# A change to a kernel

A Trainium2 kernel in raw Bass. Each change is traced through the code before it is run; then its result is given, and at the end why.

## The inputs

From the reference program:

~~~python
D_MODEL = 2048
BATCH = 1
SEQ = 512
DEPTH = 1
DEC_BATCH = 8
DEC_SEQ = 8
PAST_LEN = 4096
PAGE_SIZE = 128
HEAD_DIM = 128
N_Q_HEADS = 8
N_KV_HEADS = 2
ATTN_W = N_Q_HEADS * HEAD_DIM
KV_W = N_KV_HEADS * HEAD_DIM
LRU_W = D_MODEL // 2
N_LRU_BLOCKS = 8
LRU_BLOCK = LRU_W // N_LRU_BLOCKS
CONV_W = 4
LRU_C = 8.0
MIX_W = ATTN_W + LRU_W
IN_W = ATTN_W + 2 * KV_W + 2 * LRU_W
D_FF = 4 * D_MODEL
WINDOW = 128
ATTN_BLOCK = WINDOW
N_BUCKETS = 32
MAX_DISTANCE = 128
N_META = 16
EPS = 1e-6
kernel_name = "hymba_griffin_swa_sink_hybrid_step"
_drawn_inputs = setup_inputs
def setup_inputs(seed: int = 0) -> dict:
    key = jax.random.key(seed)
    ks = jax.random.split(key, 32)
    f32 = jnp.float32
    def nrm(k, shape, scale):
        return jax.random.normal(k, shape, f32) * scale
    kv_buf = min(WINDOW, PAST_LEN)
    u = jax.random.uniform(ks[15], (DEPTH, LRU_W), f32, 0.9, 0.999)
    a0 = u ** (1.0 / LRU_C)
    lru_lambda = jnp.log(a0) - jnp.log1p(-a0)
    return {
        "x_prompt": nrm(ks[0], (BATCH, SEQ, D_MODEL), 1.0),
        "x_sample": nrm(ks[1], (DEC_BATCH, DEC_SEQ, D_MODEL), 1.0),
        "cache_k_win": nrm(ks[2], (DEPTH, DEC_BATCH, kv_buf, N_KV_HEADS, HEAD_DIM), 1.0),
        "cache_v_win": nrm(ks[3], (DEPTH, DEC_BATCH, kv_buf, N_KV_HEADS, HEAD_DIM), 1.0),
        "state_conv": nrm(ks[4], (DEPTH, DEC_BATCH, CONV_W - 1, LRU_W), 1.0),
        "state_lru": nrm(ks[5], (DEPTH, DEC_BATCH, LRU_W), 0.5),
        "meta_tokens": nrm(ks[6], (N_META, D_MODEL), 1.0),
        "norm_mix_g": 1.0 + nrm(ks[7], (DEPTH, D_MODEL), 0.02),
        "w_in": nrm(ks[8], (DEPTH, D_MODEL, IN_W), D_MODEL ** -0.5),
        "conv_w": nrm(ks[9], (DEPTH, CONV_W, LRU_W), CONV_W ** -0.5),
        "conv_b": nrm(ks[10], (DEPTH, LRU_W), 0.01),
        "w_gate_a": nrm(ks[11], (DEPTH, N_LRU_BLOCKS, LRU_BLOCK, LRU_BLOCK), LRU_BLOCK ** -0.5),
        "b_gate_a": nrm(ks[12], (DEPTH, LRU_W), 0.01),
        "w_gate_x": nrm(ks[13], (DEPTH, N_LRU_BLOCKS, LRU_BLOCK, LRU_BLOCK), LRU_BLOCK ** -0.5),
        "b_gate_x": nrm(ks[14], (DEPTH, LRU_W), 0.01),
        "lru_lambda": lru_lambda,
        "attn_sinks": nrm(ks[16], (DEPTH, N_Q_HEADS), 1.0),
        "rel_bias": nrm(ks[17], (N_BUCKETS, N_Q_HEADS), 0.5),
        "attn_out_g": 1.0 + nrm(ks[18], (DEPTH, ATTN_W), 0.02),
        "rec_out_g": 1.0 + nrm(ks[19], (DEPTH, LRU_W), 0.02),
        "w_out": nrm(ks[20], (DEPTH, MIX_W, D_MODEL), MIX_W ** -0.5),
        "norm_mlp_g": 1.0 + nrm(ks[21], (DEPTH, D_MODEL), 0.02),
        "w_up": nrm(ks[22], (DEPTH, D_MODEL, D_FF), D_MODEL ** -0.5),
        "w_down": nrm(ks[23], (DEPTH, D_FF, D_MODEL), D_FF ** -0.5),
        "final_norm_g": 1.0 + nrm(ks[24], (D_MODEL,), 0.02),
    }
def setup_inputs(seed=0):
    import zlib
    import numpy as np
    out = dict(_drawn_inputs(seed))
    spreads = {}
    factors = {'b_gate_a': 24.069,
     'b_gate_x': 8.0,
     'attn_sinks': 8.0,
     'attn_out_g': 72.186,
     'rec_out_g': 68.452,
     'norm_mlp_g': 13.315,
     'final_norm_g': 22.616}
    for name, (base, spread) in spreads.items():
        noise = np.random.default_rng([zlib.crc32(name.encode()), seed]).standard_normal(out[name].shape)
        drawn = base * np.exp(spread * noise) if base else spread * noise
        out[name] = __import__('jax').numpy.asarray(drawn.astype(out[name].dtype))
    for name, factor in factors.items():
        out[name] = (out[name] * factor).astype(out[name].dtype)
    return out
~~~

## The kernel

This version passes the check below. Parts that the changes do not touch are left out, as marked.

~~~python
from contextlib import ExitStack
import numpy as np
import concourse.bass as bass
from concourse import mybir
F32 = mybir.dt.float32
F32R = mybir.dt.float32r
ALU = mybir.AluOpType
ACT = mybir.ActivationFunctionType
AX = mybir.AxisListType
P = 128
D_MODEL = 2048
SEQ = 512
META = 16
DEC_B = 8
DEC_T = 8
HEADS = 8
KV = 2
GQ = HEADS // KV
WINDOW = 128
LRU_W = 1024
NB = LRU_W // P
CONV_W = 4
HIST = CONV_W - 1
D_FF = 4 * D_MODEL
BUCKETS = 32
EPS = 1e-6
TP = META + SEQ
TS = DEC_B * DEC_T
T = TP + TS
HALF = T // 2
TA = T - META
HA = TA // 2
KT = D_MODEL // P
BANK = 512
SEQ_S = HIST + DEC_T
CONV_IN = HIST + TP + DEC_B * SEQ_S
LT = CONV_IN - HIST
LH = LT // 2
# ... lines 39 to 44 stand in the diff
SLABS_QKV = (HEADS + 2 * KV) * 2
SLABS_IN = SLABS_REC + SLABS_QKV
SLABS_OUT = KT * 2
S_OUT = SLABS_IN
SLABS = SLABS_IN + SLABS_OUT
G_OUT = 2 * NB + HEADS + 2 * KV
G_MLP = G_OUT + 2 * KT
NORM_X, NORM_ALL = (0, T), (META, TA)
NORM_HALF = [(0, HA), (HA, HA)]
SCALE = 128 ** -0.5
MASKED = -1e30
GY = 384
GYR = 16
GELU_C = float(np.sqrt(2.0 / np.pi))
GELU_K = 0.044715 ** 0.5
_COLS = [("g_mix", KT), ("conv_w", CONV_W * NB), ("conv_b", NB), ("b_a", NB), ("b_x", NB), ("lam", NB),
         ("g_att", HEADS), ("g_rec", NB), ("g_mlp", KT), ("g_fin", KT), ("sink_p", HEADS), ("sink_s", KV),
         ("h0", NB * DEC_B * HIST), ("hist", (NB + 1) * DEC_B * HIST)]
COL = {}
_at = 0
for _n, _w in _COLS:
# ... lines 66 to 71 stand in the diff
UP = D_FF // (2 * P)
DEPTH = KT // 2
DOWN = UP + DEPTH - 1
TILES2 = UP + DOWN
QSLOTS = DEPTH + 1
HW = HA
CW = 4 * HW
def window(v):
    if v < UP:
        return list(range(DEPTH))
    t = v - UP
    return list(range(max(0, t - DEPTH + 1), min(t + 1, UP)))
UP_SLOT = [8, 0, 1, 5, 2, 3, 4, 6]
EARLY = 4
TURN = 4
def quad_at(v, j):
    return UP_SLOT[j] if v < UP else (DEPTH - 1 + j) % QSLOTS
def quad_number(v, j):
    return j if v < UP else DEPTH + j
SUMMED = range(1, DEPTH + 1)
def diffs_before(n):
    return 3 * (n - sum(DEPTH + j < n for j in SUMMED))
FIN_BANKS = [(3, 1), (7, 5)]
X_OPERAND = [0, 1, 2, 5, 4, 3, 6]
SEEDED = [1, 2, 5, 6]
W_FREED = [5, 6, 7, 3]
W_AT = [0]
for _v in range(TILES2):
# ... lines 100 to 104 left out
for _v in range(TILES2):
# ... lines 106 to 108 left out
    elif _t > UP:
# ... lines 110 to 126 left out
        self.eng, self.sem, self.base, self.k = eng, sem, 0, 0
# ... lines 128 to 135 left out
def hymba_layer(nc, weights, x_t, params, consts, rel_bias, onehot, gy_mask, w_gates, cache_kt, cache_v,
# ... lines 137 to 158 left out
    blocks_at = region(6 * SLAB * 4)
    t2_at = region(SLAB * 4)
    pairs_at = region(3 * 2 * SLAB * 4)
# ... lines 162 to 168 left out
    ring_at = blocks_at + 3 * SLAB * 4
    w_raw = sb("w_raw", [RAW, SLAB], F32, ring_at)
    ring_at += RAW * SLAB * 4
    w_hi = [sb(f"w_hi{i}", [SLAB_K, P], F32R, ring_at + SLAB * 4 * o) for i, o in enumerate((2, 1, 5, 6))]
    w_lo = [sb(f"w_lo{i}", [SLAB_K, P], F32R, ring_at + SLAB * 4 * o) for i, o in enumerate((3, 4, 0, 7))]
    par = small("par", [NPAR])
# ... lines 175 to 185 left out
    blk = sb("blk", [6, SLAB], F32, blocks_at)
    w_t2 = sb("w_t2", [SLAB], F32, t2_at)
    w_pair = sb("w_pair", [3, 2, SLAB_K, P], F32R, pairs_at)
# ... lines 189 to 222 left out
    x_raw = sb("x_raw", [KT, T], F32, reg_x)
# ... lines 224 to 233 left out
    hs = sb("hs", [LT], F32, reg_x + 8 * LB)
    kv = sb("kv", [2 * KV, T], F32, reg_x + (KT - 2 * KV) * TILE)
    at = reg_x
    v_tok = sb("v_tok", [6, KV, P], F32, at)
    bias_s = sb("bias_s", [2, KV, P + TS], F32, at + 6144)
    q_s = sb("q_s", [KV, 2 * P], F32, at + 6144 + 3072)
    bias_p = sb("bias_p", [HEADS, 2 * P], F32, at + 6144 + 3072 + 2048)
    assert 19456 + 8192 <= (KT - 2 * KV) * TILE and 9 * LB <= (KT - 2 * KV) * TILE
    rec = sb("rec", [NB, T], F32, reg_h)
    q = sb("q", [HEADS, T], F32, reg_h + NB * TILE)
    ck = sb("ck", [DEC_B, KV, P], F32, reg_a)
    cv = sb("cv", [DEC_B, KV, P], F32, reg_a + 8192)
    probs = [sb("probs0", [GQ, 2 * P], F32, at + 19456), sb("probs1", [GQ, 2 * P], F32, at + 19456 + 4096),
             sb("probs2", [GQ, 2 * P], F32, reg_a + 8 * TILE)]
    probs_t = sb("probs_t", [2, GQ, P], F32, reg_a + 8 * TILE + 4096)
    assert 16384 <= 8 * TILE
    half_out = sb("half_out", [T], F32, stage_at)
    oneh = sb("oneh", [GY], F32, reg_h + NB * TILE)
    relb = sb("relb", [HEADS], F32, reg_h + NB * TILE + 4 * GY)
    gym = sb("gym", [GY], F32, reg_h + NB * TILE + 4 * GY + 32)
    gy = sb("gy", [GY], F32, reg_h + NB * TILE + 8 * GY + 32)
    ps = ctx.enter_context(nc.psum_tensor("ps", [P, 8, BANK], F32))
    def sem(name):
        return ctx.enter_context(nc.semaphore(name))
    raw_landed = [sem(f"raw_landed{i}") for i in range(RAW)]
    x_landed = [sem(f"x_landed{i}") for i in range(8)]
    h_landed = [sem(f"h_landed{i}") for i in range(4)]
    par_landed = sem("par_landed")
# ... lines 262 to 267 stand in the diff
    hi_ready = sem("hi_ready")
    lo_ready = sem("lo_ready")
    slab_used = sem("slab_used")
    group_out = sem("group_out")
    xhi_ready = sem("xhi_ready")
    xlo_ready = sem("xlo_ready")
    rec_lo_ready = sem("rec_lo_ready")
    x_squared = sem("x_squared")
    x_added = sem("x_added")
    sums_ready = sem("sums_ready")
    root_ready = sem("root_ready")
    var_ready = sem("var_ready")
    diag_ready = sem("diag_ready")
    spread_ready = sem("spread_ready")
    sp_atanh = sem("sp_atanh")
    rb_ready = sem("rb_ready")
    gy_ps_ready = sem("gy_ps_ready")
    gy_ready = sem("gy_ready")
    sp_exp = sem("sp_exp")
    sp_ready = sem("sp_ready")
    hist_ready = sem("hist_ready")
    pads_ready = sem("pads_ready")
    tap0_ready = sem("tap0_ready")
    conv_ready = sem("conv_ready")
    xr_kept = sem("xr_kept")
    gates_ready = sem("gates_ready")
    g_squared = sem("g_squared")
    g_poly = sem("g_poly")
# ... lines 296 to 357 left out
    def col(name, i=0, n=1):
        a = COL[name][0]
        return par[:, a + i:a + i + n]
    def dcol(name, i):
        return par[:, bass.ds(i + COL[name][0], 1)]
# ... lines 363 to 394 left out
        return quad_in[:, 0, :, :] if EARLY < n < DEPTH and n % 2 else diff[:, :, :]
    def quad_formed(v):
        if v == UP - 12:
            return DEPTH
        if UP <= v < 2 * UP - 1:
            return DEPTH + v - UP + 1
        return None
    def upper_formed(v):
        if v == UP - 12:
            return DEPTH
        if UP + 2 <= v < 2 * UP - 1:
            return DEPTH + v - UP + 1
        return None
    def diff_formed(v):
        if v == UP - 1:
            return DEPTH + 1
        return None if v == UP else quad_formed(v)
    def blk_wait(eng, v, b):
        eng.wait_ge(blk_landed[(4 * v + b) % 6], 16 * ((4 * v + b) // 6 + 1))
    block = ctx.enter_context(nc.Block())
    @block.sync
    def _(sp):
        def raw_load(i, slot, wait):
            if wait:
                sp.wait_ge(hi_ready, i * RAW + (slot - 1))
                sp.wait_ge(lo_ready, i * RAW + (slot - 1))
            sp.dma_start(w_raw[:, slot, :], weights_v[i, slot]).then_inc(raw_landed[slot], 16)
        weights_v = weights.rearrange("(i j) p n -> i j p n", j=RAW)
# ... lines 423 to 439 stand in the diff
        x_load(7)
        sp.dma_start(gate_w[:, :, :], w_gates[0]).then_inc(gate_landed, 16)
        with sp.Fori(2, SLABS // RAW) as i:
            for j in range(RAW):
                raw_load(i, j, True)
        def w_load(v, b):
            if v >= TILES2:
                return
            g = 4 * v + b
            if g >= 6:
                vo, bo = divmod(g - 6, 4)
                sp.wait_ge(wl_ready, 7 * vo + W_FREED[bo])
            elif g == 3:
                sp.wait_ge(hi_ready, SLABS)
                sp.wait_ge(lo_ready, SLABS)
            elif g == 5:
                sp.wait_ge(slab_used, SLABS)
            n = P * P * len(window(v))
            at = W_AT[v] + b * n
            sp.dma_start(w_block(v, b), w_mlp[at:at + n].rearrange("(p n) -> p n", p=P)).then_inc(blk_landed[g % 6], 16)
        def home_flat(v):
            return home(v).rearrange("p b n -> p (b n)")
        def store_hid(v):
            sp.wait_ge(hid_squared, v + 1)
            sp.dma_start(hid_dram[v], home_flat(v)).then_inc(home_stored[HOME[v]], 16)
        def store_sum(v):
            sp.wait_ge(evac, EV[v + 1])
# ... lines 467 to 562 left out
    def _(pe):
        def products(slot, k, buf, kk, first, last, meta=False):
            c0, width = (0, HALF) if meta else (META, HA)
            wh, wl = w_hi[slot][:, k, :], w_lo[slot][:, k, :]
            for part, (w, lo) in enumerate(((wh, 0), (wh, 1), (wl, 0))):
                for half in range(2):
                    ins = nc.tensor.matmul(ps[:, 2 * buf + half, 0:width], w,
                                           act_tile(lo, kk)[:, c0 + half * width:c0 + (half + 1) * width],
                                           start=first and part == 0, stop=last and part == 2)
            return ins
        def slab(s, slot, buf, k0, first, last, ready=None, meta=False):
            pe.wait_ge(hi_ready, s + 1)
            pe.wait_ge(lo_ready, s + 1)
            for k in range(SLAB_K):
                if ready is not None:
                    ready(k)
                ins = products(slot, k, buf, k0 + k, first and k == 0, last and k == SLAB_K - 1, meta)
            ins.then_inc(slab_used, 1)
        def group(g, s, slot, buf, meta=False):
            pe.wait_ge(group_out, g - 1)
            slab(s, slot, buf, 0, True, False, meta=meta)
            slab(s + 1, slot + 1, buf, 8, False, True, meta=meta)
        def token_sums(*parts, cols=NORM_ALL, bank=7):
            for t, c in enumerate(norm_blocks(cols)[0]):
                for j, part in enumerate(parts):
                    ins = nc.tensor.matmul(ps[:, bank, BANK - 8 + t:BANK - 7 + t], part[:, c:c + P], ones[:, 0:1],
                                           start=j == 0, stop=j == len(parts) - 1)
            ins.then_inc(sums_ready, 1)
        def spread(n, width=TA, bank=5):
            pe.wait_ge(diag_ready, n + 1)
            for i, c in enumerate(range(0, width, BANK)):
                w = min(BANK, width - c)
                ins = nc.tensor.matmul(ps[:, bank + i, 0:w], ones, diag[:, c:c + w], start=True, stop=True)
            ins.then_inc(spread_ready, 1)
        def spread_half(src, bank):
            nc.tensor.matmul(ps[:, bank, 0:HW], ones, src, start=True, stop=True).then_inc(spread_ready, 1)
        def xready(k):
            pe.wait_ge(xhi_ready, k + 1)
            pe.wait_ge(xlo_ready, k + 1)
        def gates(n):
            pe.wait_ge(conv_ready, n + 1)
            pe.wait_ge(gate_landed, (n + 1) * 16)
            for gi in range(2):
                for half in range(2):
# ... lines 607 to 613 stand in the diff
                token_sums(acc, cols=NORM_X)
            xready(k)
            if k == KT - 6:
                pe.wait_ge(rel_landed, 48)
                nc.tensor.matmul(ps[0:HEADS, 4, 0:GY], relb[0:BUCKETS, :], oneh[0:BUCKETS, :],
                                 start=True, stop=True).then_inc(gy_ps_ready, 1)
            for b in range(2):
                s = k // SLAB_K * 2 + b
# ... lines 622 to 627 stand in the diff
        spread(0, T)
        pe.wait_ge(group_out, 1)
        slab(4, 0, 0, 0, True, False, meta=True)
        pe.wait_ge(rb_ready, 1)
        pe.wait_ge(gy_ready, 1)
        gates(0)
        slab(5, 1, 0, 8, False, True, meta=True)
        group(3, 6, 2, 1)
        gates(1)
        with pe.Fori(2, NB) as n:
            group(n * 2, n * 4, 0, 0, meta=True)
            group(n * 2 + 1, n * 4 + 2, 2, 1)
            gates(n)
        with pe.Fori(0, KV) as j:
            group(j * 2 + 2 * NB, j * 4 + SLABS_REC, 0, 0, meta=True)
            group(j * 2 + 2 * NB + 1, j * 4 + SLABS_REC + 2, 2, 1, meta=True)
        g0, s0 = 2 * NB + 2 * KV, SLABS_REC + 4 * KV
        pe.wait_ge(group_out, g0 - 1)
        slab(s0, 0, 0, 0, True, False)
        pe.wait_ge(rec_added, NB)
        token_sums(acc)
        pe.wait_ge(group_out, 2 * NB + 2 * KV)
        pe.wait_ge(tanh_x, NB)
        for b in range(SEQ // P):
            for g in range(KV):
                i = b * KV + g
                nc.tensor.transpose(ps[:, 4 + i // 4, (i % 4) * P:(i % 4 + 1) * P],
                                    kv[:, KV + g, META + b * P:META + (b + 1) * P], ident)
# ... lines 656 to 763 left out
        def bank_free(v, i):
# ... lines 765 to 767 left out
            elif v >= UP and i in SEEDED:
                pe.wait_ge(seeded, 4 * (v - UP) + SEEDED.index(i) + 1)
            elif i == 0:
                pe.wait_ge(s1_ready, v)
            elif i == 2:
# ... lines 773 to 832 left out
                ins = nc.tensor.matmul(ps[:, 7, at:at + 1], src[:, c:c + P], ones[:, 0:1], start=opens and t == 0, stop=True,
                                       skip_group_check=True)
            return ins
        pe.wait_ge(fin_squared, 8)
        column_sums(fin_last[:, 0, :], 0, True)
        pe.wait_ge(fin_summed, 1)
        column_sums(fin_sum[:, 0, :], 0)
        column_sums(fin_sum[:, 1, :], 1)
        pe.wait_ge(fin_squared, 9)
        column_sums(fin_last[:, 2, :], 1)
        pe.wait_ge(fin_squared, 10)
        column_sums(fin_last[:, 3, :], 1)
        pe.wait_ge(fin_squared, 11)
        column_sums(fin_last[:, 1, :], 0).then_inc(sums_ready, 1)
        for half in (1, 0):
            pe.wait_ge(diag_ready, 6 - half)
            for bank in FIN_BANKS[half]:
                spread_half(fin_diag[:, half, :], bank)
    @block.scalar
    def _(act):
        def w_high(s, slot, free=True):
            act.wait_ge(raw_landed[slot % RAW], s * 8 + (16 - 8 * (slot % RAW)))
            if free:
                act.wait_ge(slab_used, s - (RING - 1))
            nc.scalar.activation(w_hi[slot][:, :, :], w_raw[:, slot % RAW, :].rearrange("p (k n) -> p k n", k=SLAB_K),
                                 ACT.Copy).then_inc(hi_ready, 1)
        def root(n, blocks=5, at=nrm):
            act.wait_ge(var_ready, n + 1)
# ... lines 861 to 867 stand in the diff
        def square_x(k):
            if k >= 3:
# ... lines 870 to 876 stand in the diff
            if k == KT - 1:
                square_x(k)
# ... lines 879 to 887 stand in the diff
        act.wait_ge(gy_ready, 1)
        act.dma_start(gy_dram.ap(), gy[0:HEADS, :].rearrange("h (o y) -> h o y", o=1).to_broadcast([HEADS, GYR, GY]))\
            .then_inc(gy_stored, 16)
        def tap0(n):
            act.wait_ge(group_out, n * 2 + 1)
            act.wait_ge(hist_ready, n + 1)
            nc.scalar.activation(xc[:, :], xp[:, 0:LT], ACT.Identity, bias=dcol("conv_b", n),
                                 scale=dcol("conv_w", n)).then_inc(tap0_ready, 1)
        def square_rec(n):
            act.wait_ge(rec_ready, n + 1)
            if not isinstance(n, int):
                act.wait_ge(rec_added, n)
            nc.scalar.activation(sq[:, 0, META:T], live_at(rec_f, n), ACT.Square).then_inc(rec_squared, 1)
        def gelu_and_gates(n):
            act.wait_ge(group_out, n * 2 + 2)
            nc.scalar.activation(gel_t[:, :], gel[:, :], ACT.Square, scale=GELU_K).then_inc(g_squared, 1)
            act.wait_ge(g_poly, n + 1)
            nc.scalar.activation(gel_t[:, :], gel_t[:, :], ACT.Tanh, scale=GELU_C).then_inc(g_tanh, 1)
        def gates(n):
            act.wait_ge(gates_ready, n + 1)
            if isinstance(n, int):
                act.wait_ge(sp_ready, 1)
            nc.scalar.activation(t_a[:, :].rearrange("p (h n) -> p h n", h=2), ps[:, 4:6, 0:LH], ACT.Tanh,
                                 bias=half_b[:, 0, bass.ds(n, 1)], scale=0.5).then_inc(tanh_a, 1)
            nc.scalar.activation(t_x[:, :].rearrange("p (h n) -> p h n", h=2), ps[:, 6:8, 0:LH], ACT.Tanh,
                                 bias=half_b[:, 1, bass.ds(n, 1)], scale=0.5).then_inc(tanh_x, 1)
            act.wait_ge(tanh_a, n + 1)
            nc.scalar.activation(t_a[:, :], t_a[:, :], ACT.Tanh, bias=sp2[:, bass.ds(n, 1)],
# ... lines 916 to 918 left out
        def rec_block(n):
            def high(i):
                w_high(n * 4 + i, i % RING)
# ... lines 922 to 943 left out
        for i in range(8):
            w_high(SLABS_REC + 4 + i, i % RING)
# ... lines 946 to 960 left out
        nc.scalar.activation(v_tok[:, 1:5, :, :].rearrange("p b g d -> p (b g d)").rearrange("p (c n) -> p c n", c=2),
                             ps[:, 4:6, :], ACT.Copy).then_inc(v_copied, 1)
        nc.scalar.activation(v_tok[0:META, 0, :, :], ps[0:META, 6, 0:KV * P].rearrange("p (g d) -> p g d", g=KV),
                             ACT.Copy).then_inc(v_copied, 1)
        nc.scalar.activation(v_tok[0:TS, 5, :, :], ps[0:TS, 7, 0:KV * P].rearrange("p (g d) -> p g d", g=KV),
                             ACT.Copy).then_inc(v_copied, 1)
# ... lines 967 to 969 left out
        with act.Fori(SLABS_REC // 4 + KV, SLABS_IN // 4 - 1) as j:
            for i in range(4):
                w_high(j * 4 + 4 + i, i)
# ... lines 973 to 988 left out
        def pt_copy(u):
# ... lines 990 to 993 left out
            if kind == "prompt" and i > 0:
                nc.scalar.activation(probs_t[:, :, :, :], ps[:, 0:2, :].rearrange("p c (h n) -> p c h n", h=GQ),
                                     ACT.Copy).then_inc(pt_copied, 1)
            elif kind == "prompt":
                nc.scalar.activation(probs_t[0:META, 0, :, :], ps[0:META, 0, :].rearrange("p (h n) -> p h n", h=GQ),
                                     ACT.Copy).then_inc(act_step, 1)
                nc.scalar.activation(probs_t[:, 1, :, :], ps[:, 1, :].rearrange("p (h n) -> p h n", h=GQ),
                                     ACT.Copy).then_inc(pt_copied, 1)
            else:
                nc.scalar.activation(probs_t[:, 0, 0, :], ps[:, 0, 0:P], ACT.Copy).then_inc(act_step, 1)
                nc.scalar.activation(probs_t[0:TS, 1, 0, :], ps[0:TS, 1, 0:P], ACT.Copy).then_inc(pt_copied, 1)
        def out(u):
            kind, i, g = UNITS[u]
            act.wait_ge(o_ready, u + 1)
            if kind == "prompt":
                nc.scalar.activation(q[:, g * GQ:(g + 1) * GQ, META + i * P:META + (i + 1) * P],
                              ps[:, 2 + u % 2, 0:GQ * P].rearrange("p (h n) -> p h n", h=GQ), ACT.Copy).then_inc(o_copied, 1)
            else:
                c0 = TP + 32 * i
                nc.scalar.activation(q[:, g * GQ:(g + 1) * GQ, c0:c0 + 32].rearrange("p h (b t) -> p b h t", b=4),
                              ps[:, 2 + u % 2, 0:P].rearrange("p (b h t) -> p b h t", b=4, h=GQ), ACT.Copy).then_inc(o_copied, 1)
        w_high(SLABS_IN, 0)
        w_high(SLABS_IN + 1, 1)
        exps(0)
        w_high(SLABS_IN + 2, 2)
        exps(1)
        w_high(SLABS_IN + 3, 3)
# ... lines 1021 to 1023 left out
        for u in range(NU + 1):
            if 2 <= u < NU:
                exps(u)
            if u < NB:
                nc.scalar.activation(act_tile(0, 8 + u)[:, META:T], rec[:, u, META:T], ACT.Copy).then_inc(xhi_ready, 1)
# ... lines 1029 to 1039 left out
        x_v = x_t.rearrange("(k p) t -> p k t", p=P)
        for i in range(4):
            act.dma_start(h_res[:, 4 * i:4 * i + 4, :], x_v[:, 4 * i:4 * i + 4, META:T]).then_inc(h_landed[i], 16)
        act.wait_ge(o_copied, NU)
        for k in range(HEADS):
            nc.scalar.activation(act_tile(0, k)[:, META:T], q[:, k, META:T], ACT.Copy, scale=col("g_att", k)).then_inc(xhi_ready, 1)
# ... lines 1046 to 1059 left out
        def gain_h(n):
# ... lines 1061 to 1063 left out
            nc.scalar.activation(quad_src(n)[:, 0:4:3, :], halves(h_tile(2 * n)), ACT.Copy,
                                 scale=col("g_mlp", 2 * n)).then_inc(u_ready, 1)
            nc.scalar.activation(quad_src(n)[:, 1:3, :], halves(h_tile(2 * n + 1)), ACT.Copy,
                                 scale=col("g_mlp", 2 * n + 1)).then_inc(u_ready, 1)
        def gain_a21(n):
            if n == DEPTH - 1:
                act.wait_ge(diff_ready, 3 * EARLY + 1)
            nc.scalar.activation(part[:, (n - EARLY) % 3, :], h_tile(2 * n)[:, HW:TA], ACT.Copy, scale=col("g_mlp", 2 * n))\
                .then_inc(a21_ready, 1)
        def gain_psum(n):
            act.wait_ge(quad_lo, n)
            act.wait_ge(diff_ready, 3 * n)
            nc.scalar.activation(ps[:, 4, 0:HW], h_tile(2 * n)[:, 0:HW], ACT.Copy, scale=col("g_mlp", 2 * n))\
                .then_inc(u_ready, 1)
            nc.scalar.activation(ps[:, 5:7, 0:HW], halves(h_tile(2 * n + 1)), ACT.Copy, scale=col("g_mlp", 2 * n + 1))\
                .then_inc(u_ready, 1)
        def quad_high(n):
# ... lines 1081 to 1087 left out
            elif n < DEPTH:
# ... lines 1089 to 1095 left out
            else:
# ... lines 1097 to 1099 left out
                elif n <= DEPTH + 2:
# ... lines 1101 to 1103 left out
            if EARLY <= n < DEPTH:
                nc.scalar.activation(quad[:, quad_slot(n), 0, 0, :], h_tile(2 * n)[:, 0:HW], ACT.Copy,
                                     scale=col("g_mlp", 2 * n))
                nc.scalar.activation(quad[:, quad_slot(n), 0, 1:3, :], halves(h_tile(2 * n + 1)), ACT.Copy,
                                     scale=col("g_mlp", 2 * n + 1)).then_inc(quad_hi, 1)
                return
            nc.scalar.activation(quad[:, quad_slot(n), 0, 0:3, :], quad_src(n)[:, 0:3, :], ACT.Copy).then_inc(quad_hi, 1)
        def diff_high(n):
# ... lines 1112 to 1115 left out
            nc.scalar.activation(quad[:, quad_slot(n), 0, 3:7, :], diff_buf(n), ACT.Copy).then_inc(diff_hi, 1)
        def w_round(v, i):
# ... lines 1118 to 1128 left out
            nc.scalar.activation(w_half(v, i, 0), w_operand(v, i), ACT.Copy).then_inc(wh_ready, 1)
        def seed(v, i):
# ... lines 1131 to 1137 left out
            nc.scalar.activation(ps[:, i, 0:HW], home(v)[:, {1: 0, 2: 3, 5: 2, 6: 1}[i], :], ACT.Copy,
                                 scale=1.0 if i in (1, 2) else -1.0).then_inc(seeded, 1)
        def unit(v):
# ... lines 1141 to 1145 left out
            nc.scalar.activation(part[:, 0, :], ps[:, 0, 0:HW], ACT.Copy).then_inc(s1_ready, 1)
# ... lines 1147 to 1161 left out
            nc.scalar.activation(part[:, 1, :], ps[:, 2, 0:HW], ACT.Copy).then_inc(p4_ready, 1)
# ... lines 1163 to 1182 left out
        for b in range(3):
            w_high(S_OUT + 4 + b, b)
        square_h(0, 0)
        w_high(S_OUT + 7, 3)
# ... lines 1187 to 1191 left out
        with act.Fori(1, KT // 2 - TURN // 2) as j:
            for b in range(2):
                w_high(j * 4 + S_OUT + 4 + 2 * b, 2 * b)
                w_high(j * 4 + S_OUT + 5 + 2 * b, 2 * b + 1)
# ... lines 1196 to 1199 left out
        for i in range(SLABS_OUT - TURN, SLABS_OUT):
            w_high(S_OUT + i, i % RING)
# ... lines 1202 to 1240 left out
        def gain_fin(f):
# ... lines 1242 to 1244 left out
            nc.scalar.activation(home(v)[:, 0:4:3, :], home(v)[:, 0:4:3, :], ACT.Copy, scale=col("g_fin", 2 * p))\
                .then_inc(fin_scaled, 1)
            nc.scalar.activation(home(v)[:, 1:3, :], home(v)[:, 1:3, :], ACT.Copy, scale=col("g_fin", 2 * p + 1))\
# ... lines 1248 to 1256 left out
        root(4, 6, nrm_b)
        gain_fin(6)
        for half in (1, 0):
            act.wait_ge(spread_ready, 9 - 2 * half)
            nc.scalar.activation(fin_rb[:, half, :], ps[:, FIN_BANKS[half][1], 0:HW], ACT.Copy).then_inc(fin_rb_ready, 1)
    @block.gpsimd
    def _(pool):
        step = Steps(pool, pool_step)
        def w_low(s, slot, free=True):
            pool.wait_ge(raw_landed[slot % RAW], s * 8 + (16 - 8 * (slot % RAW)))
            pool.wait_ge(hi_ready, s + 1)
            if free:
                pool.wait_ge(slab_used, s - (RING - 1))
            nc.gpsimd.tensor_tensor(w_lo[slot][:, :, :], w_raw[:, slot % RAW, :].rearrange("p (k n) -> p k n", k=SLAB_K),
                                    w_hi[slot][:, :, :].bitcast(F32), ALU.subtract).then_inc(lo_ready, 1)
        g = nc.gpsimd
        def history(n):
            a = COL["hist"][0]
            nc.gpsimd.tensor_copy(sample(xp, S0)[:, :, 0:HIST],
                                  par[:, bass.ds(n * (DEC_B * HIST) + a, DEC_B * HIST)].rearrange(
                                      "p (b t) -> p b t", b=DEC_B)).then_inc(hist_ready, 1)
        pool.wait_ge(sp_atanh, 1)
        pool.wait_ge(x_added, KT - 3)
        for d in (15, 13, 11, 9, 7, 5, 3, 1):
            step(g.tensor_tensor(spt[:, 0, :], spt[:, 0, :], spt[:, 3, :], ALU.mult))
            step(g.tensor_scalar(spt[:, 0, :], spt[:, 0, :], 1.0 / d, None, ALU.add))
        step(g.tensor_tensor(spt[:, 0, :], spt[:, 0, :], spt[:, 1, :], ALU.mult))
        step(g.tensor_scalar(spt[:, 0, :], spt[:, 0, :], 4.0, None, ALU.mult))
# ... lines 1285 to 1291 stand in the diff
        a = COL["hist"][0]
        nc.gpsimd.tensor_copy(sample(xp, S0)[:, :, 0:HIST],
                              par[:, a:a + DEC_B * HIST].rearrange("p (b t) -> p b t", b=DEC_B)).then_inc(hist_ready, 1)
        def kept(n):
            pool.wait_ge(conv_ready, n + 1)
            nc.gpsimd.tensor_copy(conv_f[:, bass.ds(n * 9 * HIST, HIST)], xp[:, TP:TP + HIST]).then_inc(pool_step, 1)
            nc.gpsimd.tensor_copy(conv_f[:, bass.ds(n * 9 * HIST + HIST, DEC_B * HIST)].rearrange("p (b t) -> p b t", b=DEC_B),
                                  sample(xp, S0)[:, :, DEC_T:SEQ_S]).then_inc(xr_kept, 1)
            pool.wait_ge(xr_kept, n + 1)
        def add_rec(n, first):
            pool.wait_ge(rec_squared, n + 1)
            if first:
                pool.wait_ge(sums_ready, 1)
                nc.gpsimd.tensor_copy(acc[:, META:T], sq[:, 0, META:T]).then_inc(rec_added, 1)
            else:
                pool.wait_ge(rec_added, n)
                nc.gpsimd.tensor_tensor(acc[:, META:T], acc[:, META:T], sq[:, 0, META:T], ALU.add).then_inc(rec_added, 1)
        def rec_block(n, first):
            if not first:
                for i in (4, 5):
                    w_low(n * 4 + i, i % RING)
            kept(n)
            history(n + 1)
            for i in (6, 7):
                w_low(n * 4 + i, i % RING)
            add_rec(n, first)
        step.loop(step.k)
        pool_base = step.base
# ... lines 1320 to 1337 left out
        for u in range(NU):
            if u < NB:
                pool.wait_ge(xhi_ready, KT + u + 1)
                nc.gpsimd.tensor_tensor(act_tile(1, 8 + u)[:, META:T], rec[:, u, META:T], act_tile(0, 8 + u)[:, META:T].bitcast(F32),
                                        ALU.subtract).then_inc(rec_lo_ready, 1)
# ... lines 1343 to 1388 left out
    def _(dve):
# ... lines 1390 to 1417 left out
            v.tensor_copy(dst[:, c0:c0 + w], ps[:, bank, 0:w]).then_inc(rb_ready, 1)
            dve.wait_ge(rb_ready, n + 1)
        def rsqrt(n, features, dst, cols=NORM_ALL):
            diagonals(n, features, cols)
            spread_out(n, dst, cols)
        dve.wait_ge(par_landed, 16)
        step(v.tensor_scalar(spt[:, 2, :], col("lam", 0, NB), -1.0, None, ALU.mult))
        v.tensor_tensor(spt[:, 0, :], col("lam", 0, NB), spt[:, 2, :], ALU.min).then_inc(sp_exp, 1)
        v.tensor_scalar(half_b[:, 0, :], col("b_a", 0, NB), 0.5, None, ALU.mult).then_inc(dve_step, 1)
        v.tensor_scalar(half_b[:, 1, :], col("b_x", 0, NB), 0.5, None, ALU.mult).then_inc(dve_step, 1)
        step.k += 2
        dve.wait_ge(sp_exp, 2)
        step(v.tensor_scalar(spt[:, 3, :], spt[:, 1, :], 2.0, None, ALU.add))
        step(v.reciprocal(spt[:, 3, :], spt[:, 3, :]))
        step(v.memset(spt[:, 0, :], 1.0 / 17.0))
        step(v.tensor_scalar(spt[:, 2, :], spt[:, 2, :], 0.0, 2.0, ALU.max, ALU.mult))
        step(v.tensor_tensor(spt[:, 1, :], spt[:, 1, :], spt[:, 3, :], ALU.mult))
        v.tensor_tensor(spt[:, 3, :], spt[:, 1, :], spt[:, 1, :], ALU.mult).then_inc(sp_atanh, 1)
        def slab_low(s):
            dve.wait_ge(hi_ready, s + 1)
            v.tensor_tensor(w_lo[s][:, :, :], w_raw[:, s % RAW, :].rearrange("p (k n) -> p k n", k=SLAB_K),
                            w_hi[s][:, :, :].bitcast(F32), ALU.subtract).then_inc(lo_ready, 1)
        def x_low(k):
            dve.wait_ge(xhi_ready, k + 1)
            v.scalar_tensor_tensor(act_tile(1, k)[:, :], x_raw[:, k, :], col("g_mix", k), act_tile(0, k)[:, :].bitcast(F32),
                                   ALU.mult, ALU.subtract).then_inc(xlo_ready, 1)
        def add_x(k):
            dve.wait_ge(x_squared, k + 1)
# ... lines 1446 to 1455 stand in the diff
                x_low(k)
# ... lines 1457 to 1462 stand in the diff
        spread_out(0, rb, NORM_X)
        STEPS_REC = 18
        first_base = step.k
        def rec_block(n):
            step.loop(n * STEPS_REC + first_base)
            dve.wait_ge(slab_used, n * 4 + 2)
            dve.wait_ge(hist_ready, n + 1)
            v.tensor_tensor(xp[:, HIST:HIST + HALF], ps[:, 0, 0:HALF], rb[:, 0:HALF], ALU.mult).then_inc(dve_step, 1)
            v.tensor_tensor(xp[:, HIST + HALF:HIST + TP], ps[:, 1, 0:TP - HALF], rb[:, HALF:TP], ALU.mult)\
                .then_inc(dve_step, 1)
            step.k += 2
            v.tensor_tensor(sample(xp, S0)[:, :, HIST:SEQ_S],
                            ps[:, 1, TP - HALF:HALF].rearrange("p (b t) -> p b t", b=DEC_B),
                            rb[:, TP:T].rearrange("p (b t) -> p b t", b=DEC_B), ALU.mult).then_inc(group_out, 1)
            dve.wait_ge(group_out, n * 2 + 1)
            dve.wait_ge(tap0_ready, n + 1)
            for j in range(1, CONV_W):
                ins = v.scalar_tensor_tensor(xc[:, :], xp[:, j:j + LT], dcol("conv_w", n + j * NB), xc[:, :],
                                             ALU.mult, ALU.add)
                if j < CONV_W - 1:
                    step(ins)
            ins.then_inc(conv_ready, 1)
            dve.wait_ge(slab_used, n * 4 + 4)
            v.tensor_tensor(halves(gel[:, :]), acc_pair(1), live(rb), ALU.mult).then_inc(group_out, 1)
            dve.wait_ge(g_squared, n + 1)
            v.scalar_tensor_tensor(gel_t[:, :], gel_t[:, :], 1.0, gel[:, :], ALU.add, ALU.mult).then_inc(g_poly, 1)
            dve.wait_ge(g_tanh, n + 1)
# ... lines 1490 to 1502 left out
            step(v.tensor_copy(pads[1], par[:, bass.ds(n * (DEC_B * HIST) + COL["h0"][0], DEC_B * HIST)].rearrange(
# ... lines 1504 to 1543 left out
        def front(u):
# ... lines 1545 to 1566 left out
            v.tensor_tensor(st[:, 2, hs_], sink, st[:, 0, hs_], ALU.subtract).then_inc(negmax_ready, 1)
# ... lines 1568 to 1590 left out
        for k in range(HEADS):
            dve.wait_ge(xhi_ready, KT + NB + k + 1)
            v.scalar_tensor_tensor(act_tile(1, k)[:, META:T], q[:, k, META:T], col("g_att", k), act_tile(0, k)[:, META:T].bitcast(F32),
                                   ALU.mult, ALU.subtract).then_inc(xlo_ready, 1)
# ... lines 1595 to 1610 left out
        def quad_diff(n):
# ... lines 1612 to 1621 left out
            v.tensor_tensor(d[:, 0:2, :], a1122, a21.to_broadcast([P, 2, HW]), ALU.subtract).then_inc(diff_ready, 1)
            dve.wait_ge(diff_ready, diffs_before(n) + 1)
            v.scalar_tensor_tensor(d[:, 2, :], d[:, 1, :], -1.0, a11, ALU.mult, ALU.subtract).then_inc(diff_ready, 1)
            dve.wait_ge(diff_ready, diffs_before(n) + 2)
            v.scalar_tensor_tensor(d[:, 3, :], a12, -1.0, d[:, 2, :], ALU.mult, ALU.subtract).then_inc(diff_ready, 1)
        def quad_low(n):
            dve.wait_ge(quad_hi, n + 1)
            x = ps[:, 4:7, 0:HW] if EARLY <= n < DEPTH else quad_src(n)[:, 0:3, :]
            v.tensor_tensor(quad[:, quad_slot(n), 1, 0:3, :], x, quad[:, quad_slot(n), 0, 0:3, :].bitcast(F32), ALU.subtract)\
                .then_inc(quad_lo, 1)
        def diff_low(n):
            dve.wait_ge(diff_hi, n + 1)
            v.tensor_tensor(quad[:, quad_slot(n), 1, 3:7, :], diff_buf(n),
                            quad[:, quad_slot(n), 0, 3:7, :].bitcast(F32), ALU.subtract).then_inc(diff_lo, 1)
        def w_rest(u, i):
# ... lines 1637 to 1639 left out
            v.tensor_tensor(w_half(u, i, 1), w_operand(u, i), w_half(u, i, 0).bitcast(F32), ALU.subtract).then_inc(wl_ready, 1)
# ... lines 1641 to 1656 left out
        def hid_sums(j):
# ... lines 1658 to 1664 left out
            v.tensor_tensor(diff[:, 0:2, :], c[:, 0:3:2, :], c[:, 3:4, :].to_broadcast([P, 2, HW]), ALU.subtract)\
                .then_inc(s_summed, 1)
            dve.wait_ge(s_summed, 3 * k + 1)
            v.scalar_tensor_tensor(diff[:, 2, :], diff[:, 1, :], -1.0, c[:, 0, :], ALU.mult, ALU.subtract).then_inc(s_summed, 1)
            dve.wait_ge(s_summed, 3 * k + 2)
            v.scalar_tensor_tensor(diff[:, 3, :], c[:, 1, :], -1.0, diff[:, 2, :], ALU.mult, ALU.subtract).then_inc(s_summed, 1)
# ... lines 1671 to 1681 left out
        def unit(u):
# ... lines 1683 to 1714 left out
            v.scalar_tensor_tensor(part[:, 3, :], bank[4], -1.0, part[:, 2, :], ALU.mult, ALU.subtract).then_inc(evac, 1)
            dve.wait_ge(p4_ready, u + 1)
            v.tensor_tensor(c[:, 3, :], part[:, 1, :], bank[4], ALU.subtract).then_inc(evac, 1)
# ... lines 1718 to 1726 left out
            v.tensor_tensor(c[:, 2, :], part[:, 3, :], bank[5], ALU.subtract).then_inc(evac, 1)
            w_sum(u + 1, 1)
            w_rest(u + 1, 1)
            if EVACS[u] == 7:
                dve.wait_ge(evac, EV[u] + 5)
                v.tensor_tensor(c[:, 3, :], c[:, 3, :], c[:, 2, :], ALU.subtract).then_inc(evac, 1)
# ... lines 1733 to 1735 left out
            v.tensor_tensor(c[:, 1, :], part[:, 3, :], bank[6], ALU.subtract).then_inc(evac, 1)
# ... lines 1737 to 1861 left out
_IN = ["weights", "x_t", "params", "consts", "rel_bias", "onehot", "gy_mask", "w_gates", "cache_kt", "cache_v",
# ... lines 1863 to 1865 left out
def kernel(x_prompt, x_sample, cache_k_win, cache_v_win, state_conv, state_lru, meta_tokens, norm_mix_g, w_in, conv_w,
# ... lines 1867 to 1875 left out
    def slab_rows(t, ks, m):
        return t[ks, m].transpose(1, 0, 2).reshape(1, P, SLAB)
# ... lines 1878 to 1913 left out
    parts = {"g_mix": per_channel(norm_mix_g), "conv_w": per_channel(A(conv_w)[0]), "conv_b": per_channel(conv_b),
             "b_a": per_channel(b_gate_a), "b_x": per_channel(b_gate_x), "lam": per_channel(lru_lambda),
             "g_att": per_channel(attn_out_g), "g_rec": per_channel(rec_out_g), "g_mlp": per_channel(norm_mlp_g),
             "g_fin": per_channel(A(final_norm_g)[None]), "sink_p": np.broadcast_to(sinks, (P, HEADS)),
             "sink_s": sink_s, "h0": h0.reshape(P, -1), "hist": hist.reshape(P, -1)}
    params = c(np.concatenate([parts[n] for n, _ in _COLS], axis=1))
# ... lines 1920 to 1930 left out
    arrays = {
        "weights": weights, "x_t": x_t, "params": params, "consts": consts, "rel_bias": c(A(rel_bias)),
# ... lines 1933 to 1959 left out
~~~

## The check

Each version is built for the chip and then run in the instruction-level simulator with its race detector on. The run must end, and the outputs must be finite and agree with the reference within bounds. A version can fail by a data race, a semaphore race, a deadlock, NaN or inf, wrong values, a read of memory that it has not written, or a refusal by the build. The simulator fills memory that was never written with NaN and refuses most reads of bytes that still belong to an earlier tile.

## Change 1, to the kernel above

~~~diff
--- before.py
+++ after.py
@@ -39,6 +39,7 @@
 S0 = TP + HIST
 SLAB_K = 8
 SLAB = SLAB_K * P
+HEAD_K = SLAB_K // 2
 RING = 4
 RAW = 2
 SLABS_REC = 2 * NB * 2
@@ -66,6 +67,7 @@
     COL[_n] = (_at, _w)
     _at += _w
 NPAR = _at
+PAR_HEAD = COL["g_att"][0]
 UNITS = [("prompt", i, g) for g in range(KV) for i in range(SEQ // P)] + [("sample", i, g) for g in range(KV) for i in range(2)]
 NU = len(UNITS)
 NU_PROMPT = SEQ // P * KV
@@ -262,6 +264,9 @@
     con_landed = sem("con_landed")
     rel_landed = sem("rel_landed")
     gate_landed = sem("gate_landed")
+    head_landed = [sem("head_landed0"), sem("head_landed1")]
+    head_hi = sem("head_hi")
+    head_lo = sem("head_lo")
     cache_landed = sem("cache_landed")
     gy_stored = sem("gy_stored")
     bias_landed = sem("bias_landed")
@@ -423,17 +428,23 @@
         x_v = x_t.rearrange("(k p) t -> p k t", p=P)
         def x_load(i):
             sp.dma_start(x_raw[:, 2 * i:2 * i + 2, :], x_v[:, 2 * i:2 * i + 2, :]).then_inc(x_landed[i], 16)
-        sp.dma_start(par[:, :], params).then_inc(par_landed, 16)
-        raw_load(0, 0, False)
-        x_load(0)
+        sp.dma_start(par[:, 0:PAR_HEAD], params[:, 0:PAR_HEAD]).then_inc(par_landed, 16)
+        sp.dma_start(w_raw[:, 0, 0:HEAD_K * P], weights_v[0, 0, :, 0:HEAD_K * P]).then_inc(head_landed[0], 16)
+        sp.dma_start(x_raw[:, 0:1, :], x_v[:, 0:1, :]).then_inc(head_landed[1], 16)
+        sp.dma_start(x_raw[:, 1:2, :], x_v[:, 1:2, :]).then_inc(x_landed[0], 16)
         raw_load(0, 1, False)
-        for i in range(1, 5):
+        x_load(1)
+        sp.dma_start(w_raw[:, 0, HEAD_K * P:SLAB], weights_v[0, 0, :, HEAD_K * P:SLAB]).then_inc(raw_landed[0], 16)
+        for i in range(2, 5):
             x_load(i)
+        sp.dma_start(par[:, PAR_HEAD:NPAR], params[:, PAR_HEAD:NPAR]).then_inc(par_landed, 16)
         sp.dma_start(con[:, :, :], consts).then_inc(con_landed, 16)
         sp.dma_start(oneh[0:BUCKETS, :], onehot).then_inc(rel_landed, 16)
         sp.dma_start(relb[0:BUCKETS, :], rel_bias).then_inc(rel_landed, 16)
         sp.dma_start(gym[0:HEADS, :], gy_mask).then_inc(rel_landed, 16)
-        raw_load(1, 0, True)
+        sp.wait_ge(hi_ready, 2)
+        sp.wait_ge(lo_ready, 2)
+        raw_load(1, 0, False)
         x_load(5)
         raw_load(1, 1, True)
         x_load(6)
@@ -607,7 +618,16 @@
                     ins = nc.tensor.matmul(ps[:, 4 + 2 * gi + half, 0:LH], gate_w[:, gi, :],
                                            xc[:, half * LH:(half + 1) * LH], start=True, stop=True)
             ins.then_inc(gates_ready, 1)
-        for k in range(KT):
+        pe.wait_ge(head_hi, 1)
+        pe.wait_ge(head_lo, 1)
+        for k in range(2):
+            xready(k)
+            products(0, k, 0, k, k == 0, False, True)
+        pe.wait_ge(hi_ready, 1)
+        pe.wait_ge(lo_ready, 1)
+        for k in range(2):
+            products(1, k, 1, k, k == 0, False)
+        for k in range(2, KT):
             if k == KT - 1:
                 pe.wait_ge(con_landed, 16)
                 pe.wait_ge(x_added, KT - 1)
@@ -622,6 +642,9 @@
                 if k % SLAB_K == 0:
                     pe.wait_ge(hi_ready, s + 1)
                     pe.wait_ge(lo_ready, s + 1)
+                if k == HEAD_K and b == 0:
+                    pe.wait_ge(hi_ready, 2)
+                    pe.wait_ge(lo_ready, 2)
                 ins = products(s, k % SLAB_K, b, k, k == 0, k == KT - 1, b == 0)
                 if k % SLAB_K == SLAB_K - 1:
                     ins.then_inc(slab_used, 1)
@@ -861,7 +884,9 @@
             nc.scalar.activation(at[:, 0, 0:blocks], at[:, 1, 0:blocks], ACT.Sqrt).then_inc(root_ready, 1)
         act.wait_ge(sp_exp, 1)
         nc.scalar.activation(spt[:, 1, :], spt[:, 0, :], ACT.Exp).then_inc(sp_exp, 1)
-        w_high(0, 0, False)
+        act.wait_ge(head_landed[0], 16)
+        nc.scalar.activation(w_hi[0][:, 0:HEAD_K, :], w_raw[:, 0, 0:HEAD_K * P].rearrange("p (k n) -> p k n", k=HEAD_K),
+                             ACT.Copy).then_inc(head_hi, 1)
         def x_high(k):
             nc.scalar.activation(act_tile(0, k)[:, :], x_raw[:, k, :], ACT.Copy, scale=col("g_mix", k))\
                 .then_inc(xhi_ready, 1)
@@ -870,7 +895,9 @@
                 act.wait_ge(x_added, k - 2)
             nc.scalar.activation(acc[:, :] if k == 0 else sq[:, k % 2, :], x_raw[:, k, :], ACT.Square).then_inc(x_squared, 1)
         for k in range(KT):
-            if k % 2 == 0:
+            if k == 0:
+                act.wait_ge(head_landed[1], 16)
+            elif k % 2 == 0 or k == 1:
                 act.wait_ge(x_landed[k // 2], 16)
             if k in (6, 8):
                 w_high(k // 2 - 1, k // 2 - 1, False)
@@ -879,9 +906,17 @@
                 x_high(k)
                 continue
             x_high(k)
-            if k == 0:
+            if k == 1:
+                square_x(0)
                 w_high(1, 1, False)
-            square_x(k)
+            if k == 3:
+                act.wait_ge(raw_landed[0], 16)
+                nc.scalar.activation(w_hi[0][:, HEAD_K:, :],
+                                     w_raw[:, 0, HEAD_K * P:SLAB].rearrange("p (k n) -> p k n", k=HEAD_K),
+                                     ACT.Copy).then_inc(hi_ready, 1)
+            if k > 0:
+                square_x(k)
+        act.wait_ge(par_landed, 32)
         w_high(4, 0)
         w_high(5, 1)
         root(0)
@@ -1285,7 +1320,7 @@
         g.tensor_tensor(sp2[:, :], spt[:, 0, :], spt[:, 2, :], ALU.add).then_inc(sp_ready, 1)
         w_low(4, 0)
         w_low(5, 1)
-        pool.wait_ge(par_landed, 16)
+        pool.wait_ge(par_landed, 32)
         pool.wait_ge(x_squared, KT)
         pool.wait_ge(xlo_ready, KT)
         step(nc.gpsimd.memset(xp[:, 0:HIST], 0.0))
@@ -1446,10 +1481,20 @@
             if k >= 2:
                 dve.wait_ge(x_added, k - 1)
             v.tensor_tensor(acc[:, :], acc[:, :], sq[:, k % 2, :], ALU.add).then_inc(x_added, 1)
-        slab_low(0)
+        dve.wait_ge(head_hi, 1)
+        v.tensor_tensor(w_lo[0][:, 0:HEAD_K, :], w_raw[:, 0, 0:HEAD_K * P].rearrange("p (k n) -> p k n", k=HEAD_K),
+                        w_hi[0][:, 0:HEAD_K, :].bitcast(F32), ALU.subtract).then_inc(head_lo, 1)
         x_low(0)
-        slab_low(1)
-        for k in range(1, KT):
+        x_low(1)
+        dve.wait_ge(hi_ready, 1)
+        v.tensor_tensor(w_lo[1][:, :, :], w_raw[:, 1, :].rearrange("p (k n) -> p k n", k=SLAB_K),
+                        w_hi[1][:, :, :].bitcast(F32), ALU.subtract).then_inc(lo_ready, 1)
+        add_x(1)
+        for k in range(2, KT):
+            if k == 4:
+                dve.wait_ge(hi_ready, 2)
+                v.tensor_tensor(w_lo[0][:, HEAD_K:, :], w_raw[:, 0, HEAD_K * P:SLAB].rearrange("p (k n) -> p k n", k=HEAD_K),
+                                w_hi[0][:, HEAD_K:, :].bitcast(F32), ALU.subtract).then_inc(lo_ready, 1)
             if k in (7, 8):
                 slab_low(k - 5)
             if k < KT - 1:
@@ -1457,6 +1502,7 @@
                 add_x(k)
         add_x(KT - 1)
         x_low(KT - 1)
+        dve.wait_ge(par_landed, 32)
         diagonals(0, D_MODEL, NORM_X)
         dve.wait_ge(gy_ps_ready, 1)
         v.tensor_tensor(gy[0:HEADS, :], ps[0:HEADS, 4, 0:GY], gym[0:HEADS, :], ALU.add).then_inc(gy_ready, 1)
~~~

### Trace

1. The diff, hunk by hunk.
- Constants: `HEAD_K` = 4 and `PAR_HEAD = COL["g_att"][0]`, splitting `par` between `lam` and `g_att`.
- Semaphores: `head_landed[0..1]`, `head_hi`, `head_lo`.
- sync: `par` becomes two DMAs, both on `par_landed`. `w_raw[:, 0]` becomes two halves, on `head_landed[0]` and `raw_landed[0]`. `x_raw` tiles 0 and 1 are split over `head_landed[1]` and `x_landed[0]`. `raw_load(1, 0)` now waits for 2 on `hi_ready` and `lo_ready`.
- tensor: k = 0, 1 are peeled (slab 0 into banks 0-1, slab 1 into banks 2-3), and a wait is added at k = 4.
- scalar: the first half of `w_hi[0]`, reordered squares, the second half at k = 3, and a wait `par_landed` 32.
- gpsimd: wait 16 becomes 32.
- vector: half subtractions, a reordered start, and a wait of 32 before `diagonals`.

2. Which columns does each `par` half hold? `_COLS` order puts g_mix, conv_w, conv_b, b_a, b_x and lam below `PAR_HEAD`. The rest, g_att through hist, is the tail. Early readers are vector (`lam`, `b_a`, `b_x`, `g_mix`) and scalar (`g_mix`). Scalar starts after `act.wait_ge(sp_exp, 1)`, which vector increments after its own wait on `par_landed`. The tail's first printed reader on gpsimd is the `hist` copy, behind `pool.wait_ge(par_landed, 32)`. Vector's `h0` copy in `rec_block` follows `dve.wait_ge(par_landed, 32)`. Scalar's `g_att` reads follow its wait of 32. Data coverage closes if the counts mean what they say.

3. Slab numbering. `hi_ready` used to rise as slab 0, slab 1. Now slab 1 gives 1 (`w_high(1, 1, False)` at k = 1) and slab 0's second half gives 2 (k = 3). `lo_ready` follows the same order: vector's `w_lo[1]` gives 1 and `w_lo[0][:, HEAD_K:]` at k = 4 gives 2. Does PE match this? Its peeled slab 0 products use k = 0, 1 of the first half, behind `head_hi` and `head_lo`. Slab 1 products wait for 1 and 1. For k = 2, 3, slab 0 is still in its first half. At k = 4, b = 0 it waits for 2 and 2. At k = 8 the waits are s + 1 = 3 and 4. This matches.

4. PE accumulation. The peeled calls pass `first` as `k == 0`, so bank pairs 0-1 and 2-3 each start once. The flag `True` for slab 0 is meta and slab 1 takes the default False, as `b == 0` gives in the loop. The loop at k = 2 passes `k == 0` False. `slab_used` still increments at k = 7 and 15. No group is started twice.

5. Raw slot reuse. `raw_load(1, 0)` overwrites all of slot 0. Readers are scalar's two halves and vector's two halves. The waits of 2 and 2 come after both second halves, and the first halves come earlier on the same in-order engines. ScalarE and VectorE queues are strict FIFO by the Trainium skill's PSUM page. `raw_load(1, 1, True)` computes 1·2 + 0 = 2, covering slab 1. The `raw_landed[0]` values stay 16, 32, 48: slab 2 waits 16 + 16 = 32, slab 4 waits 32 + 16 = 48. The first increment is consumed by scalar before `hi_ready` 2, so the next DMA on that semaphore is ordered after it.

6. Could the start deadlock? Scalar: first half, x_high(0), x_high(1), square 0, slab 1, square 1, x_high(2), square 2, x_high(3), slab 0 second half, square 3 (needs `x_added` 1). Vector: low half, x_low(0), x_low(1), slab 1 low (hi 1), add_x(1) (`x_squared` 2), then k = 2 and k = 3 (`x_squared` 4), then hi 2. Scalar's `x_added` 1 comes from add_x(1), which needs only square 1. At scalar k = 6 `w_high(2, 2)` needs `raw_landed[0]` 32, whose load needs `lo_ready` 2, given by vector at k = 4 after add_x(3). No cycle. In the last trip, k = 15, scalar squares first and vector calls add_x(15) outside the loop, as before.

7. x data and squares. Tile 0 is guarded by `head_landed[1]` 16, and tile 1 by `x_landed[0]` 16 through `or k == 1`. At k = 3 no wait is needed, since `x_landed[1]` was waited at k = 2. `acc` is written by square 0 and read by add_x(1) after `x_squared` 2. `sq[:, 1]` is rewritten by square 3 after `x_added` 1, and `sq[:, 0]` by square 4 after `x_added` 2. This closes.

8. Operand legality: the half views have 4·128 = 512 columns, `rearrange` with k = 4 matches `[:, 0:HEAD_K, :]`, and `HEAD_K:` covers the other 4. The DMAs are plain fp32 on sync. No growth in SBUF.

9. Now `par_landed`. sync issues `par[:, 0:PAR_HEAD]` with +16. It then issues head weights, x tile 0, x tile 1, `raw_load(0, 1, False)`, `x_load(1)`, the second half weights and `x_load(2..4)`. Then comes `par[:, PAR_HEAD:NPAR]` with +16 on the same semaphore. Is there any `sp.wait_ge` between the two? None: the first is `sp.wait_ge(hi_ready, 2)`, after the second `par` DMA, con and rel. So both can be in flight together.

10. Who waits at an intermediate value? `dve.wait_ge(par_landed, 16)` at vector's start. The Trainium skill's DMA page says each DMA's increment is up to 16 separate +1 writes by independent engines, and that two in-flight DMAs sharing one semaphore let the later one's early completions fill the earlier one's count; it asks for one semaphore per in-flight slot. Same-queue issue does not order completions. So 16 may be made of, say, 15 from the head and 1 from the tail, with some partitions of `lam` or `g_mix` still unwritten. Nothing makes the tail's issue depend on vector having passed its wait of 16.

11. Do other shared semaphores have the same shape? `rel_landed` takes three DMAs but PE waits for the full 48. `x_landed`, `head_landed` and `h_landed` have one semaphore per DMA. `raw_landed` reloads are gated by `hi_ready`. Before the change `par_landed` had a single DMA. Only `par_landed` now mixes a partial wait with two unordered increments. The full waits of 32 are sound.

12. Weighing. Banks, slab counts, raw reuse and start order all close. The one fault is the wait for 16 on `par_landed`, which increments of two unordered DMAs can meet. It is structural, not dependent on a slow schedule, and is vector's first instruction. The remaining doubt is whether the detector counts same-queue DMAs as ordered, in which case values would be right. The forecast is a semaphore race.

Verdict before the run: it fails with a semaphore race (chance of passing: 27 in 100).

### Result

The version failed with a semaphore race.

~~~text
SemaphoreRace: SP (I-135) increments semaphore 114:par_landed from 16 to 32 and is not ordered after DVE (I-19572)'s wait for it >= 16, which can be met by SP (I-125) (incremented it to 16) and also by this update: on hardware the wait may pass after either.
~~~

## Trying a fix

Step 10 found this fault. In the message, SP (I-125) is the load of `par[:, 0:PAR_HEAD]`, SP (I-135) the tail load, and DVE (I-19572) `dve.wait_ge(par_landed, 16)`. The tail needs its own semaphore; its three waiters then count 16 there.

~~~diff
--- before.py
+++ after.py
@@ -268,4 +268,5 @@
     head_hi = sem("head_hi")
     head_lo = sem("head_lo")
+    par_tail_landed = sem("par_tail_landed")
     cache_landed = sem("cache_landed")
     gy_stored = sem("gy_stored")
@@ -438,5 +439,5 @@
         for i in range(2, 5):
             x_load(i)
-        sp.dma_start(par[:, PAR_HEAD:NPAR], params[:, PAR_HEAD:NPAR]).then_inc(par_landed, 16)
+        sp.dma_start(par[:, PAR_HEAD:NPAR], params[:, PAR_HEAD:NPAR]).then_inc(par_tail_landed, 16)
         sp.dma_start(con[:, :, :], consts).then_inc(con_landed, 16)
         sp.dma_start(oneh[0:BUCKETS, :], onehot).then_inc(rel_landed, 16)
@@ -917,5 +918,5 @@
             if k > 0:
                 square_x(k)
-        act.wait_ge(par_landed, 32)
+        act.wait_ge(par_tail_landed, 16)
         w_high(4, 0)
         w_high(5, 1)
@@ -1321,5 +1322,5 @@
         w_low(4, 0)
         w_low(5, 1)
-        pool.wait_ge(par_landed, 32)
+        pool.wait_ge(par_tail_landed, 16)
         pool.wait_ge(x_squared, KT)
         pool.wait_ge(xlo_ready, KT)
@@ -1503,5 +1504,5 @@
         add_x(KT - 1)
         x_low(KT - 1)
-        dve.wait_ge(par_landed, 32)
+        dve.wait_ge(par_tail_landed, 16)
         diagonals(0, D_MODEL, NORM_X)
         dve.wait_ge(gy_ps_ready, 1)
~~~

Each `par` load now has one semaphore and every wait asks for its full 16. Scalar reaches the head columns through `sp_exp`, and the gpsimd `hist` copy needs only the tail. The patch adds one semaphore to the kernel's count. What remains is a second fault hidden behind the first, in left-out lines or in the reordered start; the slab counts, raw slot reuse and start order recount cleanly, so a pass is likely. Chance of passing: 88 in 100.

The patched version passed the check.

The pass confirms that the race on `par_landed` is gone and that no second fault that this check reports was hidden behind it; the patched version was not run on a chip. The patch cures the fault: `par_landed` and `par_tail_landed` now count one DMA each, and each wait on them asks for all of it. It keeps both loads free to overlap and gives up only one more semaphore. No other printed place needs the same mend.

## Why change 1 failed

The deciding rule is that a wait at a partial count shared by two DMAs in flight holds only if the second DMA's increment is ordered after that wait, or after the increments that the wait counted. The Trainium skill's DMA page gives the ground: up to 16 engines finish independently. Before the change one DMA fed the semaphore, so 16 could only mean the whole of `par`.

A chip could be harmed: vector could read `lam` or `b_a` on partitions not yet written.

The trace in hindsight. Steps 9 and 10 decided it, and both hold. Recounted: `raw_landed[0]` waits 32 for slab 2 (16 + 16) and 48 for slab 4; `raw_load(1, 1, True)` computes 1·2 + 0 = 2; `HEAD_K * P` is 512. Step 12's doubt, whether same-queue DMAs count as ordered, is settled by the message for these two increments of one semaphore: they do not. The slab renumbering, slot reuse and start order that steps 3 to 7 closed also stand in the patched version, which passed. Step 2 on `h0` and `g_att` readers rested partly on left-out lines.

To carry over. When one DMA is split into two on the same semaphore, look for any wait at the first one's count, and check that the second DMA's issue is ordered after that wait, or after the increments that the wait counts; otherwise each part needs its own semaphore or every wait must ask for the full sum.
